# A change to a kernel

A Trainium2 kernel in Tile. Each change is traced through the code before it is run; then its result is given, and at the end why.

## The inputs

From the reference program:

~~~python
D_MODEL = 2048
BATCH = 1
SEQ = 128
DEPTH = 1
DEC_BATCH = 1
DEC_SEQ = 512
PAST_LEN = 128
GRID_W = 64
MIX_W = D_MODEL
GROUP_W = MIX_W // 4
POOL_WINDOWS = (2, 4, 8, 16)
POOL_CH = GROUP_W // len(POOL_WINDOWS)
LRU_W = GROUP_W
LRU_BLOCKS = 8
LRU_BLOCK_W = LRU_W // LRU_BLOCKS
LRU_CONV = 4
LRU_C = 8.0
CM_W = GROUP_W
CM_CONV = 31
NA_HEADS = 8
NA_HEAD_DIM = GROUP_W // NA_HEADS
NA_KH = 8
NA_KW = 16
Q_BLOCK = 128
D_FF = ((8 * D_MODEL // 3 + 255) // 256) * 256
N_MOD = 6
P_POOL = 0
P_LRU_X = P_POOL + GROUP_W
P_LRU_G = P_LRU_X + LRU_W
P_CM = P_LRU_G + LRU_W
P_QKV = P_CM + 2 * CM_W
D_IN = P_QKV + 3 * GROUP_W
EPS = 1e-6
NEG_INF = -1e30
kernel_name = 'hybrid_pool_lru_conv_natten_prefix_step'
~~~

The reference program's inputs, by name, type and shape:

~~~text
x_prompt: float32 [1, 128, 2048]
x_sample: float32 [1, 512, 2048]
cache_k: float32 [1, 1, 128, 8, 64]
cache_v: float32 [1, 1, 128, 8, 64]
state_lru: float32 [1, 1, 2, 512]
c: float32 [1, 2048]
c_ctx: float32 [2048]
w_ada: float32 [1, 2048, 12288]
b_ada: float32 [1, 12288]
g_pre_mix: float32 [1, 2048]
g_post_mix: float32 [1, 2048]
g_pre_ffn: float32 [1, 2048]
g_post_ffn: float32 [1, 2048]
w_in: float32 [1, 2048, 4096]
pool_w: float32 [1, 4, 128, 128]
pool_scale: float32 [1, 512]
lru_conv_w: float32 [1, 4, 512]
lru_conv_b: float32 [1, 512]
lru_gate_w: float32 [1, 2, 2, 8, 64, 64]
lru_gate_b: float32 [1, 2, 2, 512]
lru_lambda: float32 [1, 2, 512]
cm_dw_w: float32 [1, 31, 512]
cm_dw_b: float32 [1, 512]
cm_ln_g: float32 [1, 512]
cm_ln_b: float32 [1, 512]
cm_pw_w: float32 [1, 512, 512]
cm_pw_b: float32 [1, 512]
na_rpb: float32 [1, 8, 15, 31]
w_out: float32 [1, 2048, 2048]
ffn_w1: float32 [1, 2048, 5632]
ffn_w3: float32 [1, 2048, 5632]
ffn_w2: float32 [1, 5632, 2048]
~~~

## The kernel

This version passes the check below. Parts that the changes do not touch are left out, as marked.

~~~python
from contextlib import ExitStack
import concourse.bass as bass
import concourse.tile as tile
from concourse import mybir
from concourse._compat import with_exitstack
F32 = mybir.dt.float32
F32R = mybir.dt.float32r
AF = mybir.ActivationFunctionType
ALU = mybir.AluOpType
AX = mybir.AxisListType
P = 128
D = 2048
TP = 128
TS = 512
T = TP + TS
NT = T // P
# ... lines 17 to 24 stand in the diff
WINDOWS = (2, 4, 8, 16)
SEQS = ((0, TP), (TP, TS))
V_GPM, V_GPF, V_PS, V_LCW, V_LCB, V_LGB, V_LAM, V_H0 = 0, 16, 32, 36, 52, 56, 72, 80
V_DWW, V_DWB, V_LNG, V_LNB, V_PWB, V_BADA = 88, 212, 216, 220, 224, 228
NV = 228 + 96
def f32(ap):
    return ap.bitcast(F32)
class Stream:
    def __init__(self, nc, pools, part_pools):
        self.nc, self.pools, self.part_pools = nc, pools, part_pools
        self.items, self.pieces = [], []
        self.loaded = self.cut = self.at = 0
        self.ahead = 0
        self.out = {k: 0 for k in pools}
        self.part_out = [0] * len(part_pools)
        self.raw, self.parts = {}, {}
    def add(self, src, dims, split, where="raw"):
        j = len(self.items)
        self.items.append((src, dims, split, where))
        self.pieces += [(j, 0), (j, 1)] if split else [(j, None)]
# ... lines 45 to 57 left out
    def load(self):
        while self.loaded < len(self.items):
            src, dims, split, where = self.items[self.loaded]
            pool, most = self.pools[where]
            if self.out[where] >= most:
                return
            t = pool().tile([P, 1024], F32, tag="raw", name=f"raw{self.loaded}")
            self.nc.sync.dma_start(out=self.view(t, dims), in_=src)
            self.raw[self.loaded] = t
            self.out[where] += 1
            self.loaded += 1
    def cut_ahead(self, upto):
        while self.cut <= upto and self.cut < len(self.pieces):
            j, half = self.pieces[self.cut]
            if j >= self.loaded:
                return
            src, dims, split, where = self.items[j]
            if split:
# ... lines 76 to 82 left out
                hi = pool.tile([P, 512], F32R, tag="hi", name=f"hi{self.cut}")
                lo = pool.tile([P, 512], F32R, tag="lo", name=f"lo{self.cut}")
# ... lines 85 to 92 left out
    def take(self, hold=0):
        i = self.at
        for j in [j for j in self.parts if j < i - hold]:
            self.part_out[self.parts.pop(j)[2]] -= 1
        for j in [j for j in self.raw if not self.items[j][2] and j < self.pieces[i][0]]:
            self.raw.pop(j)
            self.out[self.items[j][3]] -= 1
        self.load()
        self.cut_ahead(i)
        self.load()
        self.cut_ahead(i + self.ahead)
        self.load()
        self.at += 1
        j, half = self.pieces[i]
        src, dims, split, where = self.items[j]
        if split:
            hi, lo, _ = self.parts[i]
            d = (dims[0] // 2,) + tuple(dims[1:])
            return self.view(hi, d), self.view(lo, d)
        return self.view(self.raw[j], dims)
@with_exitstack
def backbone(ctx: ExitStack, tc: tile.TileContext, a, outs):
    nc = tc.nc
# ... lines 116 to 126 stand in the diff
        return ps.tile([P, 512], F32, tag="b", name=name)
    def mm(out, lhsT, rhs, start, stop):
        nc.tensor.matmul(out=out, lhsT=lhsT, rhs=rhs, start=start, stop=stop)
    vec = const.tile([P, NV], F32, name="vec")
# ... lines 131 to 134 left out
    cs = const.tile([P, KD, 32], F32, name="cs")
    S1 = const.tile([P, KD, 2], F32, name="S1")
    H1 = const.tile([P, KD, 2], F32, name="H1")
    S2 = const.tile([P, KD, 2], F32, name="S2")
    H2 = const.tile([P, KD, 2], F32, name="H2")
    gm1 = const.tile([P, 512], F32, name="gm1")
    gm2 = const.tile([P, 512], F32, name="gm2")
# ... lines 142 to 151 stand in the diff
    pools = {}
    def scope(name, bufs=1, **kw):
        c = ExitStack()
        return c.enter_context(tc.tile_pool(name=name, bufs=bufs, **kw)), c
    def small(name):
        return smallp.tile([P, 1], F32, tag="r", name=name, bufs=12)
# ... lines 158 to 166 left out
    def rsqrt(r, v, t):
        for _ in rsqrt_steps(r, v, t):
            pass
    def token_sum(b, src, first, last):
        for t in range(NT):
            mm(b[:, t:t + 1], src[:, t * P:(t + 1) * P], ones, first, last)
    def spread(v, name):
        bs = [bank(name + "a"), bank(name + "b")]
        for t in range(NT):
            b, c = (bs[0], t) if t < 3 else (bs[1], t - 3)
            mm(b[:, c * P:(c + 1) * P], v[:, t:t + 1].to_broadcast([P, P]), ident, True, True)
        return bs
# ... lines 179 to 184 stand in the diff
            self.key = key
        def __gt__(self, n):
            return more[self.key] > n
    st = Stream(nc, {"raw": (lambda: rawp, 4), "ada": (lambda: pools["ada"], 5)},
                [(lambda: partp, 4), (lambda: pools["part"], Count("n"))])
    w_in, w_out, w1, w3, w2 = a["w_in"], a["w_out"], a["w1"], a["w3"], a["w2"]
# ... lines 191 to 197 stand in the diff
    for i in range(4):
        order += [("lx", i, 4 + i), ("lg", i, 8 + i)]
    for i in range(4):
        order += [("q", i, 20 + i), ("k", i, 24 + i), ("v", i, 28 + i)]
# ... lines 202 to 204 left out
    TAPS, WAIT, WAIT2 = 3, 3, 3
    N_KEPT = 8
    first_order = [order[n][2] for n in range(31, -1, -1)]
    def step(items, emit):
        for it in items:
            st.add(*it)
        return emit
    def add(pairs):
        return [step(items, emit) for items, emit in pairs]
    def merge(main, side, upto=None):
        upto = upto or len(main)
        out, j = [], 0
        for i, m in enumerate(main):
            out.append(m)
            e = min(len(side), (len(side) * (i + 1) + upto - 1) // upto)
            out += side[j:e]
            j = e
        return out + side[j:]
    fillers = []
    def advance(n=1):
        for _ in range(n):
            for f in list(fillers):
                try:
                    next(f)
                except StopIteration:
                    fillers.remove(f)
# ... lines 231 to 233 left out
    acc_bank = {}
    def ada_steps(m0, sub, dS, dH, vg, then=None):
        def one(k):
            def emit():
                g = st.take()
                if k == 0:
                    acc_bank[m0, sub] = bank(f"ada{m0}_{sub}")
                b = acc_bank[m0, sub]
                for j in range(4):
                    mm(b[32 * j:32 * j + 32, 0:256], cs[:, k, :],
                       g[:, j // 2, 256 * (j % 2):256 * (j % 2) + 256], k == 0, k == KD - 1)
                if k == KD - 1:
                    fillers.append(ada_end(m0, sub, dS, dH, vg, then))
            return [ada_item(m0, sub, k)], emit
        return [one(k) for k in range(KD)]
    def ada_end(m0, sub, dS, dH, vg, then):
        b = acc_bank.pop((m0, sub))
        t = rowp.tile([P, 512], F32, tag="row", name=f"am{m0}_{sub}")
        (nc.vector.tensor_copy if m0 == 0 else nc.scalar.copy)(t[:, 0:256], b[:, 0:256])
        yield
        pt = bank(f"at{m0}_{sub}")
# ... lines 255 to 257 left out
        ks = slice(4 * sub, 4 * sub + 4)
        for m, q0, dst in ((m0, 0, dH), (m0 + 1, 2, dS)):
            bias = vec[:, V_BADA + 16 * m + 4 * sub:V_BADA + 16 * m + 4 * sub + 4].rearrange(
                "p (j b o) -> p j b o", b=2, o=1)
            nc.vector.tensor_tensor(
                out=dst[:, ks, :].rearrange("p (j b) c -> p j b c", b=2),
                in0=pv[:, q0:q0 + 2, :, 0:2], in1=bias.to_broadcast([P, 2, 2, 2]), op=ALU.add)
# ... lines 265 to 267 left out
            in1=vec[:, vg + 4 * sub:vg + 4 * sub + 4].rearrange("p (k o) -> p k o", o=1).to_broadcast([P, 4, 2]),
            op=ALU.mult)
        if then is not None:
# ... lines 271 to 304 stand in the diff
    def gemm_b(b0, b1, hi, lo, ks, first, last):
        for kk, k in enumerate(ks):
            s0, s1 = first and kk == 0, last and kk == len(ks) - 1
            for w, r, x, y in ((hi, Rh, s0, False), (hi, Rl, False, False), (lo, Rh, False, s1)):
                if b0 is not None:
                    mm(b0[:, 0:XA], w[:, kk, :], r[k][:, 0:XA], x, y)
                if b1 is not None:
                    mm(b1[:, 0:T - XA], w[:, kk, :], r[k][:, XA:T], x, y)
    def sb(name):
        return pools["s"].tile([P, T], F32, tag="s", name=name)
# ... lines 315 to 320 left out
    def first_step(i):
        fs = first_order[2 * i:2 * i + 2]
        def emit(e):
            hi, lo = st.take()
            f = fs[e]
            b0, b1 = bank(f"w{f}a"), bank(f"w{f}b")
            gemm_b(b0, b1, hi[:, 0], lo[:, 0], range(KC0), True, True)
            t = sb(f"u{f}")
            nc.scalar.copy(t[:, 0:XA], b0[:, 0:XA])
            nc.scalar.copy(t[:, XA:T], b1[:, 0:T - XA])
            if 2 * i + e < 32 - N_KEPT:
                nc.gpsimd.dma_start(out=ud[f], in_=t)
            else:
                parts[f] = t
            advance()
        src = a["w_in"][i * 2:i * 2 + 2, :, 0:KC0, :].rearrange("f p k c -> p f k c")
# ... lines 337 to 340 left out
    def last_step(n):
        kind, i, f = order[n]
        def emit(g):
# ... lines 344 to 346 left out
            b0, b1 = acc_bank["w"]
            k0 = KC0 + 6 * g
            hi, lo = st.take()
            gemm_b(b0, b1, hi, lo, range(k0, k0 + 3), g == 0, False)
            advance()
            hi, lo = st.take()
# ... lines 353 to 390 left out
    def attention():
# ... lines 392 to 396 left out
        def pre(hp):
# ... lines 398 to 408 left out
            for t in range(4):
                c0, n = cols(t)
# ... lines 411 to 421 left out
            for t in range(4):
                c0, n = cols(t)
# ... lines 424 to 428 left out
            for t in range(4):
                c0, n = cols(t)
# ... lines 431 to 438 left out
        def score(hp, t):
# ... lines 440 to 442 left out
            for e in range(2):
# ... lines 444 to 446 left out
                else:
                    c0, n = cols(t)
# ... lines 449 to 455 left out
            if t == 4:
# ... lines 457 to 461 left out
                for b, pr, s4 in both:
                    nc.scalar.activation(out=pr[:, 0:P], in_=b[:, 0:P], func=AF.Exp, scale=0.125,
                                         bias=s4[:, 0:1], accum_out=s4[:, 1:2])
# ... lines 465 to 586 left out
                cm["sum"] = sb("cmsum")
            if i:
                nc.gpsimd.tensor_tensor(out=cm["sum"], in0=cm["sum"] if i > 1 else cm[0], in1=o, op=ALU.add)
# ... lines 590 to 628 left out
        for _ in range(2):
# ... lines 630 to 677 left out
    def lru():
# ... lines 679 to 705 left out
        def scan(d, i):
            a_, b_, m_ = ri.pop((i, 0)), ri.pop((i, 1)), ms_.pop(i)
# ... lines 708 to 725 left out
        for i in range(4):
# ... lines 727 to 733 left out
            for j, d in ((0, -2), (1, -1), (3, 1)):
                for s0, n in SEQS:
                    lo_, hi_ = max(0, -d), min(n, n - d)
# ... lines 737 to 797 left out
    xt = []
# ... lines 799 to 804 left out
        xt[k] = None
    def h_make(k):
        t = xt[k]
        for cond, s in ((0, slice(0, TP)), (1, slice(TP, T))):
# ... lines 809 to 832 left out
    wbank, mix, gbank = {}, {}, {}
    def wout_step(n, gi, ts):
        y0, kg = kgroups[gi]
        def emit():
            if gi == 0:
                for t in ts:
                    wbank[t] = bank(f"wo{n}_{t}")
            if gi == 5 and 0 in ts:
                gbank["G"] = pools["x"].tile([P, 512], F32, tag="g0", name=f"g0_{n}")
                gate_rows(0, 0, gbank["G"], slice(n * 512, n * 512 + 512))
            for kk in range(2):
                hi, lo = st.take()
                k = y0 + kk
                s0, s1 = gi == 0 and kk == 0, gi == 7 and kk == 1
                for t in ts:
                    tt = slice(t * P, (t + 1) * P)
                    mm(wbank[t], Rh[k][:, tt], hi[:, 0, :], s0, False)
                    mm(wbank[t], Rh[k][:, tt], lo[:, 0, :], False, False)
                    mm(wbank[t], Rl[k][:, tt], hi[:, 0, :], False, s1)
                    if s1:
                        b = wbank.pop(t)
                        cc = slice(n * 512, n * 512 + 512)
                        if t not in mix:
                            mix[t] = pools["x"].tile([P, D], F32, tag="mix", name=f"mix{t}", bufs=5)
                        jk = pools["x"].tile([P, 512], F32, tag="tm", name=f"jk{n}_{t}", bufs=3)
                        nc.scalar.activation(out=jk, in_=b, func=AF.Square, accum_out=ssq[:, t, n:n + 1])
                        g = gbank.pop("G") if t == 0 else gbank[1][:, cc]
                        nc.vector.tensor_tensor(out=mix[t][:, cc], in0=b, in1=g, op=ALU.mult)
                advance()
        return [(w_out[kg, n], (2, 512), True)], emit
    p_wo = [add([wout_step(0, gi, range(NT)) for gi in range(8)])]
# ... lines 864 to 906 stand in the diff
            b = wbank.pop(t)
            cc = slice(n * 512, n * 512 + 512)
            if c == 0:
                if t not in acc:
                    acc[t] = pools["x"].tile([P, D], F32, tag="acc", name=f"acc{t}", bufs=5)
                nc.scalar.copy(acc[t][:, cc], b)
            else:
                nc.vector.tensor_tensor(out=acc[t][:, cc], in0=b, in1=acc[t][:, cc], op=ALU.add)
            if last:
                jk = pools["x"].tile([P, 512], F32, tag="jk", name=f"jf{n}_{t}")
                nc.scalar.activation(out=jk, in_=acc[t][:, cc], func=AF.Square, accum_out=ssq[:, t, n:n + 1])
                g = G2[:, 0 if t == 0 else 1, cc]
                if n < 2:
                    (nc.gpsimd if n else nc.vector).tensor_tensor(out=acc[t][:, cc], in0=acc[t][:, cc], in1=g, op=ALU.mult)
                else:
                    gated[t, n] = tailp.tile([P, 512], F32, tag="gt", name=f"gt{n}_{t}", bufs=4)
                    (nc.gpsimd if n == 2 else nc.vector).tensor_tensor(out=gated[t, n], in0=acc[t][:, cc], in1=g, op=ALU.mult)
                if n == 3:
# ... lines 925 to 946 stand in the diff
                for t in range(NT):
                    for i in range(8):
                        if i % 4 == 0:
                            wbank[t] = bank(f"f2l_{i}_{t}")
# ... lines 951 to 957 stand in the diff
        nc.vector.tensor_scalar(out=e, in0=e, scalar1=1.0 / D, scalar2=EPS, op0=ALU.mult, op1=ALU.add)
        nc.vector.tensor_scalar(out=v, in0=ssq[:, t, 3:4], scalar1=1.0 / D, scalar2=e,
                                op0=ALU.mult, op1=ALU.add)
        rsqrt(rs, v, w)
        for n in (2, 3, 0, 1):
            cc = slice(n * 512, n * 512 + 512)
            o = acc[t][:, cc]
            if n == 0 or (n == 1 and t < NT - 1):
                nc.scalar.activation(out=o, in_=o, func=AF.Copy, scale=rs)
                nc.gpsimd.tensor_tensor(out=o, in0=o, in1=x2s[t][:, cc], op=ALU.add)
            else:
                nc.vector.scalar_tensor_tensor(out=o, in0=gated.pop((t, n)) if n >= 2 else o, scalar=rs,
                                               in1=x2s[t][:, cc], op0=ALU.mult, op1=ALU.add)
            if n % 2:
                cw = slice((n - 1) * 512, (n + 1) * 512)
                nc.sync.dma_start(out=y_all[t * P:(t + 1) * P, cw], in_=acc[t][:, cw])
    def rms_scale(t, n, name, at=0):
        v, r, w = small("v" + name), small("r" + name), small("w" + name)
        nc.vector.tensor_reduce(out=v, in_=ssq[:, t, at:at + n], axis=AX.X, op=ALU.add)
        nc.vector.tensor_scalar(out=v, in0=v, scalar1=1.0 / D, scalar2=EPS, op0=ALU.mult, op1=ALU.add)
        rsqrt(r, v, w)
# ... lines 979 to 1000 stand in the diff
    def decay():
        lam = vec[:, V_LAM:V_LAM + 8]
        z, s_, q_, p_, m_ = (sm[:, i, :] for i in range(5))
# ... lines 1004 to 1006 left out
        nc.scalar.activation(out=z, in_=z, func=AF.Exp, scale=-1.0)
        nc.vector.tensor_scalar(out=s_, in0=z, scalar1=2.0, scalar2=None, op0=ALU.add)
        yield
        nc.vector.reciprocal(out=s_, in_=s_)
        nc.vector.tensor_tensor(out=s_, in0=s_, in1=z, op=ALU.mult)
        yield
        nc.vector.tensor_tensor(out=q_, in0=s_, in1=s_, op=ALU.mult)
        nc.vector.tensor_scalar(out=p_, in0=q_, scalar1=1.0 / 17, scalar2=1.0 / 15, op0=ALU.mult, op1=ALU.add)
        yield
        for n in (13, 11, 9, 7, 5, 3, 1):
            nc.vector.tensor_tensor(out=p_, in0=p_, in1=q_, op=ALU.mult)
# ... lines 1018 to 1049 left out
    st.ahead = 12
# ... lines 1051 to 1053 left out
    ada_ctx.close()
    fillers += [mixers()]
    pool_f = pooling()
    for e, main in zip(p_c1, is_main):
        e()
        if main:
            advance()
            if ready.get(("v", 3)) and pool_f not in fillers and not ready.get("pool"):
                fillers.append(pool_f)
                ready["pool"] = True
    ready["w_in"] = True
    for i in range(4):
        put_f32(Y_LRU + i, y_lru.pop(i))
    run(p_wo[0][0:4])
    drain()
    for i in range(4):
# ... lines 1070 to 1077 stand in the diff
    run(p_wo[0][4:])
    run(p_wo[1])
    dgs, x_next = {}, {}
    def x_load(t, n):
        if t < NT:
            x = pools["x"].tile([P, 512], F32, tag="xt", name=f"xm{t}_{n}", bufs=4)
            nc.gpsimd.dma_start(out=x, in_=a["x"][t * P:(t + 1) * P, n * 512:(n + 1) * 512])
            x_next[t, n] = x
    def chain_a(t):
        xp = pools["x"]
        rs = rms_scale(t, 4, f"m{t}")
        for n in range(4):
            cc = slice(n * 512, n * 512 + 512)
            nc.vector.scalar_tensor_tensor(out=mix[t][:, cc], in0=mix[t][:, cc], scalar=rs, in1=x_next.pop((t, n)),
                                           op0=ALU.mult, op1=ALU.add)
            x_load(t + 1, n)
            if n == 1:
                yield
        nc.gpsimd.dma_start(out=x2d[t], in_=mix[t])
        for n in range(4):
            cc = slice(n * 512, n * 512 + 512)
            jk = xp.tile([P, 512], F32, tag="tm", name=f"jm{n}_{t}", bufs=3)
# ... lines 1100 to 1106 stand in the diff
    def chain_b(t):
        cond = 0 if t == 0 else 1
        xp = pools["x"]
        dg = dgs.pop(t)
        tt = slice(t * P, (t + 1) * P)
        for kq in range(4):
            b = bank(f"tp{t}_{kq}")
# ... lines 1114 to 1158 stand in the diff
        gate_rows(1, cond, G2[:, cond, :])
    x2s = []
    for t in range(NT):
        x = tailp.tile([P, D], F32, name=f"x2_{t}")
        nc.gpsimd.dma_start(out=x, in_=x2d[t])
# ... lines 1164 to 1174 stand in the diff
    + [x + i for i in range(3, -1, -1) for x in (8, 4)] + [x + i for i in range(3, -1, -1) for x in (16, 12)]
)
_CONST = {}
def _constants():
    import numpy as np
    if not _CONST:
        m = np.full((8, 16, 3, 32), -1e30, np.float32)
        for ty, t in enumerate((0, 1, 3)):
            for cl in range(16):
                s = min(max(16 * t + cl - 8, 0), 48) - (16 * t - 8)
                m[:, cl, ty, s:s + 16] = 0.0
        _CONST["cst"] = np.concatenate([np.eye(128, dtype=np.float32), m.reshape(128, 96)], axis=1)
        inv = np.zeros((4, 640), np.float32)
        for g, w in enumerate(WINDOWS):
            for s0, n in SEQS:
                pos = np.arange(n)
                lo, hi = np.clip(pos - w // 2, 0, n), np.clip(pos - w // 2 + w, 0, n)
                inv[g, s0:s0 + n] = 1.0 / (hi - lo)
        _CONST["inv"] = inv
    return _CONST
def _layout(x):
    import numpy as np
    A = {k: np.asarray(v) for k, v in x.items()}
    fm = lambda v, n: np.moveaxis(v.reshape(v.shape[:-1] + (n, 128)), -1, 0).reshape(128, -1)
    o = {}
    xa = np.concatenate([A["x_prompt"][0], A["x_sample"][0]], axis=0)
    o["x"] = xa
    o["xT"] = xa.T.reshape(16, 128, 640)
# ... lines 1203 to 1214 stand in the diff
    o["pw_w"] = A["cm_pw_w"][0]
    o["pool_w"] = A["pool_w"][0]
    gw = A["lru_gate_w"][0].reshape(4, 4, 2, 64, 64)
    bd = np.zeros((4, 4, 2, 64, 2, 64), np.float32)
    for e in range(2):
        bd[:, :, e, :, e, :] = gw[:, :, e]
    o["gate_w"] = bd.reshape(16, 128, 128).transpose(1, 0, 2)
    wide = np.zeros((8, 15, 48), np.float32)
    wide[:, :, 8:39] = A["na_rpb"][0]
    rp = np.stack([wide[:, :, 15 - cl:47 - cl] for cl in range(16)]).reshape(16, 8, 480)
    o["rpb"] = np.stack([rp[:, :, (7 - r) * 32:(7 - r) * 32 + 256] for r in range(8)]).reshape(128, 8, 256)
    ba = A["b_ada"][0]
    rows = np.zeros((2, 2, 128, 512), np.float32)
    for i, (m, g) in enumerate(((2, "g_post_mix"), (5, "g_post_ffn"))):
        rows[i, 0] = np.repeat(ba[m * 2048:(m + 1) * 2048].reshape(4, 512), 32, axis=0)
        rows[i, 1] = np.repeat(A[g][0].reshape(4, 512), 32, axis=0)
    o["rows"] = rows
# ... lines 1232 to 1241 left out
def kernel(**inputs):
# ... lines 1243 to 1252 left out
    for i, shape in enumerate(((T, D), (TP, 512), (TP, 512), (2, 512))):
        outs.append(nc.dram_tensor(f"out_{i}_dram", shape, F32, kind="ExternalOutput").ap())
# ... lines 1255 to 1260 left out
~~~

## The check

Each version is built for the chip and then run in the instruction-level simulator with its race detector on. The run must end, and the outputs must be finite and agree with the reference within bounds. A version can fail by a data race, a semaphore race, a deadlock, NaN or inf, wrong values, a read of memory that it has not written, or a refusal by the build. The simulator fills memory that was never written with NaN and refuses most reads of bytes that still belong to an earlier tile. Tile gives a tile its slot at its first write; tiles of one tag take their slots in the order in which the code first writes them, while other ready work may be reordered; a deadlock over slots is found when the kernel is built.

## Change 1, to the kernel above

~~~diff
--- before.py
+++ after.py
@@ -17,8 +17,10 @@
 KD = D // P
 KH = 4
 NFF = 44
-CF = 4
-NC = NFF // CF
+TH = T // 2
+KP = KD // 2
+CHUNKS = (8, 8, 8, 8, 8, 4)
+NC = len(CHUNKS)
 XA = 384
 EPS = 1e-6
 GW = 64
@@ -116,11 +118,14 @@
     y_all, o_k, o_v, o_st = outs
     pool = lambda name, bufs=1, **kw: ctx.enter_context(tc.tile_pool(name=name, bufs=bufs, **kw))
     const = pool("const")
-    rawp = pool("rawp", 4)
-    partp = pool("partp", 4)
-    rowp = pool("rowp", 2)
-    rctx = ExitStack()
-    resid = rctx.enter_context(tc.tile_pool(name="resid", bufs=1, side="right"))
+    smallp = pool("smallp")
+    wctx = ExitStack()
+    rawp = wctx.enter_context(tc.tile_pool(name="rawp", bufs=4))
+    partp = wctx.enter_context(tc.tile_pool(name="partp", bufs=4))
+    rowp = wctx.enter_context(tc.tile_pool(name="rowp", bufs=2))
+    rhctx, rlctx = ExitStack(), ExitStack()
+    rhp = rhctx.enter_context(tc.tile_pool(name="rhp", bufs=1, side="right"))
+    rlp = rlctx.enter_context(tc.tile_pool(name="rlp", bufs=1, side="right"))
     ps = pool("ps", 8, space=bass.MemoryType.PSUM)
     dram = pool("dram", 1, space=bass.MemoryType.DRAM)
     def bank(name):
@@ -142,10 +147,9 @@
     lc = const.tile([P, 2, 8], F32, name="lc")
     sm = const.tile([P, 8, 8], F32, name="sm")
     ssq = const.tile([P, NT, 8], F32, name="ssq")
-    smallp = pool("smallp")
     mask = cst[:, P:P + 96].rearrange("p (t j) -> p t j", t=3)
-    RhG = [resid.tile([P, 4, T], F32R, name=f"RhG{k}") for k in range(KD // 4)]
-    RlG = [resid.tile([P, 4, T], F32R, name=f"RlG{k}") for k in range(KD // 4)]
+    RhG = [rhp.tile([P, 4, T], F32R, name=f"RhG{k}") for k in range(KD // 4)]
+    RlG = [rlp.tile([P, 4, T], F32R, name=f"RlG{k}") for k in range(KD // 4)]
     Rh = [RhG[k // 4][:, k % 4, :] for k in range(KD)]
     Rl = [RlG[k // 4][:, k % 4, :] for k in range(KD)]
     HALF = (slice(0, XA), slice(XA, T))
@@ -179,6 +183,7 @@
     ud = dram.tile([32, P, T], F32, name="ud")
     x2d = dram.tile([NT, P, D], F32, name="x2d")
     gd = dram.tile([2, 2, D], F32, name="gd")
+    ggd = dram.tile([NFF // 2, P, 2, T], F32, name="ggd")
     more = {"n": 0}
     class Count:
         def __init__(self, key):
@@ -191,7 +196,7 @@
     def ada_item(m0, sub, k):
         return (a["w_mod"][m0 // 3, sub, k], (2, 512), False, "ada" if m0 == 0 else "raw")
     def gate_item(m, half, k):
-        return (a["w_gate"][m // 3, half, k], (1024,), False)
+        return (a["w_gate"][m // 3, half, k], (4, 256), False)
     order = []
     for i in range(4):
         order += [("ca", i, 12 + i), ("cg", i, 16 + i)]
@@ -271,34 +276,32 @@
             for k in range(4 * sub, 4 * sub + 4):
                 then(k)
                 yield
-    def gate_steps(m, dst, row, burst=KD):
+    def gate_steps(m, dst, row):
         def one(k, half):
+            cc = slice(half * 256, half * 256 + 256)
             def emit():
-                if k % burst == 0 and half == 0:
-                    acc_bank[m] = bank(f"gate{m}_{k}")
-                if k == (KD - 4 if burst == KD else 0) and half == 0:
-                    rws = [rowp.tile([P, 512], F32, tag="row", name=f"row{m}_{i}") for i in range(2)]
+                if k == 0:
+                    acc_bank[m] = bank(f"gate{m}_{half}")
+                if k == KD - 4:
+                    rws = [rowp.tile([P, 512], F32, tag="row", name=f"row{m}_{half}_{i}") for i in range(2)]
                     for i in range(2):
-                        nc.gpsimd.dma_start(out=rws[i], in_=a["rows"][row, i])
+                        nc.gpsimd.dma_start(out=rws[i][:, cc], in_=a["rows"][row, i, :, cc])
                     acc_bank[m, "rows"] = rws
                 b = acc_bank[m]
                 g = st.take()
-                for j in range(2):
-                    q = 2 * half + j
-                    mm(b[32 * q:32 * q + 32, :], cs[:, k, :], g[:, 512 * j:512 * j + 512],
-                       k % burst == 0, k % burst == burst - 1)
-                if k % burst == burst - 1 and half == 1:
+                for q in range(4):
+                    mm(b[32 * q:32 * q + 32, 0:256], cs[:, k, :], g[:, q, :], k == 0, k == KD - 1)
+                if k == KD - 1:
                     b = acc_bank.pop(m)
-                    rws = acc_bank[m, "rows"]
-                    nc.vector.tensor_tensor(out=dst, in0=b, in1=rws[0] if k < burst else dst, op=ALU.add)
-                    if k == KD - 1:
-                        nc.vector.tensor_tensor(out=dst, in0=dst, in1=rws[1], op=ALU.mult)
-                        acc_bank.pop((m, "rows"))
+                    rws = acc_bank.pop((m, "rows"))
+                    nc.vector.tensor_tensor(out=dst[:, cc], in0=b[:, 0:256], in1=rws[0][:, cc], op=ALU.add)
+                    nc.vector.tensor_tensor(out=dst[:, cc], in0=dst[:, cc], in1=rws[1][:, cc], op=ALU.mult)
+                    if half:
                         for cond in range(2):
                             nc.gpsimd.dma_start(out=gd[row, cond].rearrange("(q x) -> q x", q=4),
                                                 in_=dst[cond:P:32, :])
             return [gate_item(m, half, k)], emit
-        return [one(k, half) for k in range(KD) for half in range(2)]
+        return [one(k, half) for half in range(2) for k in range(KD)]
     u = {}
     parts = {}
     ready = {}
@@ -864,43 +867,161 @@
     p_wo.append(add([wout_step(1, gi, range(NT)) for gi in range(8)]))
     for ts in ((0, 1, 2), (3, 4)):
         p_wo.append(add([wout_step(n, gi, ts) for n in (2, 3) for gi in range(8)]))
-    gh, gl, acc, hb, late, gated = {}, {}, {}, {}, [], {}
-    def ff1_step(f, which, kh, part="XY"):
-        wsrc = w1 if which == 0 else w3
-        def emit():
-            key = f, which
-            if kh == 0:
-                b = hb.get(key, [None, None])
-                for i, p_ in enumerate("XY"):
-                    if p_ in part:
-                        b[i] = bank(f"h{which}_{f}{p_}")
-                hb[key] = b
-            b0, b1 = hb[key]
-            for h in range(2):
-                hi, lo = st.take()
-                k0 = kh * 8 + h * 4
-                gemm_b(b0 if "X" in part else None, b1 if "Y" in part else None, hi, lo,
-                       range(k0, k0 + 4), k0 == 0, k0 == 12)
-                advance(1)
-            if kh == 1 and "Y" in part:
-                hb.pop(key)
-                fp = pools["x"]
-                if which == 0:
-                    s = fp.tile([P, T], F32, tag="si", name=f"si{f}", bufs=2)
-                    nc.scalar.activation(out=s[:, 0:XA], in_=b0[:, 0:XA], func=AF.Silu)
-                    nc.scalar.activation(out=s[:, XA:T], in_=b1[:, 0:T - XA], func=AF.Silu)
-                    hb["s"] = s
-                else:
-                    s = hb["s"]
-                    nc.vector.tensor_tensor(out=s[:, 0:XA], in0=b0[:, 0:XA], in1=s[:, 0:XA], op=ALU.mult)
-                    nc.vector.tensor_tensor(out=s[:, XA:T], in0=b1[:, 0:T - XA], in1=s[:, XA:T], op=ALU.mult)
-                    gh[f] = fp.tile([P, T], F32R, tag="gh", name=f"gh{f}", bufs=6)
-                    gl[f] = fp.tile([P, T], F32R, tag="gl", name=f"gl{f}", bufs=6)
-                    nc.scalar.copy(gh[f], s)
-                    nc.vector.tensor_tensor(out=gl[f], in0=s, in1=f32(gh[f]), op=ALU.subtract)
-        return [(wsrc[f, :, kh * 8:kh * 8 + 8, :], (8, P), True)], emit
+    NP = 7
+    TOKENS = (((0, 0), (1, 1), ALU.add), ((0, 1), (1, 1), ALU.subtract), ((0, 0), None, None),
+              ((1, 0), (0, 0), ALU.subtract), ((0, 0), (0, 1), ALU.add), ((1, 1), None, None),
+              ((1, 0), (1, 1), ALU.add))
+    WEIGHTS = (((0, 0), (1, 1), ALU.add, False), ((1, 0), (1, 1), ALU.add, False), ((0, 1), (1, 1), ALU.subtract, False),
+               ((0, 1), (0, 0), ALU.add, True), ((1, 1), None, None, True), ((1, 0), (0, 0), ALU.subtract, True),
+               ((0, 0), None, None, True))
+    BLOCKS = ((0, 0), (1, 1), (1, 0), (0, 1))
+    ch, cl, hal = [None] * NP, [None] * NP, [None, None]
+    units = [(p, wh) for p in range(NFF // 2) for wh in range(2)]
+    raw, half, held, cs_, bk = {}, {}, {}, {}, {}
+    N_W, N_HI = 5, 3
+    room = {"w": 0, "hi": 0, "plain": 0, "most": 2, "extra": []}
+    at = {"load": 0}
+    def slot(name, dt=F32, tag="w", own=False):
+        if dt == F32 and room["extra"] and not own:
+            return room["extra"].pop(0), "extra"
+        most = N_W if tag == "w" else N_HI
+        if room[tag] >= most or (dt == F32 and room["plain"] >= room["most"]):
+            return None
+        room[tag] += 1
+        room["plain"] += dt == F32
+        return pools["w"].tile([P, KP, P], dt, tag=tag, name=name, bufs=most), ("plain" if dt == F32 else tag)
+    def give(got):
+        if got[1] == "extra":
+            room["extra"].append(got[0])
+        elif got[1] == "plain":
+            room["plain"] -= 1
+            room["w"] -= 1
+        else:
+            room[got[1]] -= 1
+    def load_weights(upto=None):
+        while at["load"] < min(4 * len(units), upto or 9999):
+            if upto is None and len(room["extra"]) + min(room["most"] - room["plain"], N_W - room["w"]) < 2:
+                return
+            u_, b_ = divmod(at["load"], 4)
+            p, wh = units[u_]
+            kf = BLOCKS[b_]
+            got = slot(f"B{kf[0] + 1}{kf[1] + 1}_{wh}_{p}", own=upto is not None and kf[1] == 0)
+            assert got is not None, "no room for a block"
+            nc.sync.dma_start(out=got[0], in_=(w1 if wh == 0 else w3)[p, kf[0], kf[1]])
+            raw[u_, kf] = got
+            at["load"] += 1
+    def weight_sum(s):
+        u_, i = divmod(s, NP)
+        x, y, op, last = WEIGHTS[i]
+        for kf in (x, y):
+            if kf is not None and (u_, kf) not in raw:
+                load_weights()
+                assert (u_, kf) in raw, ("no room for a block", s, room, list(raw))
+        bx = raw[u_, x]
+        t = bx
+        if y is not None:
+            if not last:
+                t = slot(f"t{i}_{u_}")
+                assert t is not None, "no room for a sum"
+            nc.vector.tensor_tensor(out=t[0], in0=bx[0], in1=raw[u_, y][0], op=op)
+        if last:
+            raw.pop((u_, x))
+        hi = slot(f"hi{i}_{u_}", F32R, "hi")
+        nc.scalar.copy(hi[0], t[0])
+        half[s] = (t, hi)
+    def weight_low(s):
+        t, hi = half.pop(s)
+        u_, i = divmod(s, NP)
+        lo = slot(f"lo{i}_{u_}", F32R)
+        assert lo is not None, "no room for a part"
+        nc.vector.tensor_tensor(out=lo[0], in0=t[0], in1=f32(hi[0]), op=ALU.subtract)
+        give(t)
+        held[s] = (hi, lo)
+    def product(s):
+        u_, i = divmod(s, NP)
+        hi, lo = held.pop(s)
+        b = bk[u_, i] = bank(f"m{i}_{u_}")
+        o = b[:, 0:TH]
+        for j in range(KP):
+            mm(o, hi[0][:, j, :], ch[i][:, j, :], j == 0, False)
+            mm(o, hi[0][:, j, :], cl[i][:, j, :], False, False)
+        for j in range(KP):
+            mm(o, lo[0][:, j, :], ch[i][:, j, :], False, j == KP - 1)
+        give(lo)
+        give(hi)
+    def gather(s):
+        u_, i = divmod(s, NP)
+        p, wh = units[u_]
+        c = cs_[wh]
+        c11, c12, c21, c22 = c[:, 0, 0:TH], c[:, 1, 0:TH], c[:, 0, TH:T], c[:, 1, TH:T]
+        b = bk.pop((u_, i))[:, 0:TH]
+        def plus(o):
+            nc.vector.tensor_tensor(out=o, in0=b, in1=o, op=ALU.add)
+        def minus(o):
+            nc.vector.scalar_tensor_tensor(out=o, in0=b, scalar=-1.0, in1=o, op0=ALU.mult, op1=ALU.add)
+        if i == 0:
+            nc.scalar.copy(c22, b)
+            nc.scalar.copy(c11, b)
+        elif i == 1:
+            plus(c11)
+        elif i == 2:
+            nc.scalar.copy(c12, b)
+            plus(c22)
+        elif i == 3:
+            plus(c22)
+        elif i == 4:
+            plus(c12)
+            minus(c11)
+        elif i == 5:
+            plus(c11)
+            nc.scalar.copy(c21, b)
+        else:
+            plus(c21)
+            minus(c22)
+            if wh == 0:
+                nc.scalar.activation(out=c, in_=c, func=AF.Silu)
+            else:
+                nc.vector.tensor_tensor(out=c, in0=c, in1=cs_[0], op=ALU.mult)
+                nc.gpsimd.dma_start(out=ggd[p], in_=c)
+    def token_sums(i):
+        x, y, op = TOKENS[i]
+        blk = lambda q, t, k: hal[t][:, 4 * q + k:4 * q + 4:2, :]
+        srcs = []
+        for q in range(4):
+            qs = slice(2 * q, 2 * q + 2)
+            src, got = blk(q, *x), None
+            if y is not None:
+                got = slot(f"ts{i}_{q}")
+                v = got[0].rearrange("p a b -> p (a b)")[:, 0:2 * TH].rearrange("p (a b) -> p a b", a=2)
+                nc.vector.tensor_tensor(out=v, in0=src, in1=blk(q, *y), op=op)
+                src = v
+            nc.scalar.copy(ch[i][:, qs, :], src)
+            srcs.append((qs, src, got))
+            if q:
+                token_low(i, *srcs[q - 1])
+        token_low(i, *srcs[3])
+    def token_low(i, qs, src, got):
+        nc.vector.tensor_tensor(out=cl[i][:, qs, :], in0=src, in1=f32(ch[i])[:, qs, :], op=ALU.subtract)
+        if got is not None:
+            give(got)
+    gh, gl, acc, late, gated = {}, {}, {}, [], {}
+    F0 = [sum(CHUNKS[:c]) for c in range(NC)]
+    def g_load(p):
+        if p < NFF // 2:
+            r = pools["x"].tile([P, 2, T], F32, tag="graw", name=f"graw{p}", bufs=2)
+            nc.gpsimd.dma_start(out=r, in_=ggd[p])
+            gh["raw", p] = r
+    def g_split(p):
+        r = gh.pop(("raw", p))
+        for e in range(2):
+            f = 2 * p + e
+            gh[f] = pools["g"].tile([P, T], F32R, tag="gh", name=f"gh{f}")
+            gl[f] = pools["g"].tile([P, T], F32R, tag="gl", name=f"gl{f}")
+            nc.scalar.copy(gh[f], r[:, e, :])
+            nc.vector.tensor_tensor(out=gl[f], in0=r[:, e, :], in1=f32(gh[f]), op=ALU.subtract)
     def ff2_step(c, n, kg):
         cc = slice(n * 512, n * 512 + 512)
+        cf = CHUNKS[c]
         last = c == NC - 1
         by_tile = last and n >= 2
         def evac(t, n):
@@ -925,22 +1046,22 @@
                     final(t)
         def part(t, kk, hi, lo):
             tt = slice(t * P, (t + 1) * P)
-            f = c * CF + kk
+            f = F0[c] + kk
             mm(wbank[t], gh[f][:, tt], hi[:, 0, :], kk == 0, False)
             mm(wbank[t], gh[f][:, tt], lo[:, 0, :], False, False)
-            mm(wbank[t], gl[f][:, tt], hi[:, 0, :], False, kk == 3)
+            mm(wbank[t], gl[f][:, tt], hi[:, 0, :], False, kk == cf - 1)
         def emit():
             for h in range(2):
                 kk = 2 * kg + h
                 if by_tile:
-                    late.append(st.take(hold=len(late)))
+                    late.append(st2.take(hold=len(late)))
                     continue
-                hi, lo = st.take()
+                hi, lo = st2.take()
                 for t in range(NT):
                     if kk == 0:
                         wbank[t] = bank(f"f2_{c}_{n}_{t}")
                     part(t, kk, hi, lo)
-                    if kk == 3:
+                    if kk == cf - 1:
                         evac(t, n)
                 advance(1)
             if len(late) == 8:
@@ -951,7 +1072,7 @@
                         part(t, i % 4, *late[i])
                         if i % 4 == 3:
                             evac(t, 2 + i // 4)
-        return [(w2[c * CF // 2 + kg, n], (2, 512), True)], emit
+        return [(w2[F0[c] // 2 + kg, n], (2, 512), True)], emit
     def final(t):
         e, v, rs, w = small(f"ef{t}"), small(f"vf{t}"), small(f"rf{t}"), small(f"wf{t}")
         nc.vector.tensor_reduce(out=e, in_=ssq[:, t, 0:3], axis=AX.X, op=ALU.add)
@@ -979,22 +1100,7 @@
         return r
     def gate_rows(row, cond, to, cols=slice(0, D)):
         nc.gpsimd.dma_start(out=to, in_=gd[row, cond:cond + 1, cols].to_broadcast([P, cols.stop - cols.start]))
-    XYF = [(0, 0), (0, 1), (1, 0), (1, 1)]
-    p_x = add([ff1_step(f, wh, kh, "X") for f, wh in XYF for kh in range(2)])
-    p_y = add([ff1_step(f, wh, kh, "Y") for f, wh in XYF for kh in range(2)])
-    ff = []
-    gate2 = gate_steps(5, gm2, 1, 2)
-    for c in range(NC + 1):
-        g1 = []
-        if c < NC:
-            for f in range(c * CF, c * CF + CF):
-                if f >= 2:
-                    g1 += [ff1_step(f, wh, kh) for wh in range(2) for kh in range(2)]
-        g2 = [] if c == 0 else [ff2_step(c - 1, n, kg) for n in range(4) for kg in range(2)]
-        if c < NC:
-            ff.append(add(g1[0:4] + g2 + merge(g1[4:], gate2[4 * c - 4:4 * c] if c else [])))
-        else:
-            ff.append(add(g2))
+    p_g2 = add(gate_steps(5, gm2, 1))
     def run(lst):
         for e in lst:
             e()
@@ -1070,8 +1176,8 @@
         put_f32(Y_ATT + i, y_att.pop(i))
     s_ctx.close()
     pools["x"], x_ctx = scope("xp")
-    pools["part"], part_ctx = scope("partx", 4)
-    more["n"] = 4
+    pools["part"], part_ctx = scope("partx", 3)
+    more["n"] = 3
     G = pools["x"].tile([P, D], F32, tag="G", name="G")
     gate_rows(0, 1, G)
     gbank[1] = G
@@ -1100,7 +1206,7 @@
             nc.scalar.activation(out=jk, in_=mix[t][:, cc], func=AF.Square, accum_out=ssq[:, t, 4 + n:5 + n])
         yield
         r2 = rms_scale(t, 4, f"n{t}", 4)
-        dg = xp.tile([P, P], F32, tag="dg", name=f"dg{t}", bufs=2)
+        dg = xp.tile([P, P], F32, tag="dg", name=f"dg{t}", bufs=5)
         nc.vector.tensor_scalar(out=dg, in0=ident, scalar1=r2, scalar2=None, op0=ALU.mult)
         dgs[t] = dg
         yield
@@ -1114,45 +1220,130 @@
             for j in range(4):
                 k = 4 * kq + j
                 mm(b[:, j * P:(j + 1) * P], mix[t][:, k * P:(k + 1) * P], dg, True, True)
-            tm = xp.tile([P, 512], F32, tag="tm", name=f"tm{t}_{kq}", bufs=3).rearrange("p (j c) -> p j c", j=4)
             for j in range(4):
                 k = 4 * kq + j
-                nc.scalar.activation(out=tm[:, j, :], in_=b[:, j * P:(j + 1) * P], func=AF.Identity,
-                                     scale=S2[:, k, cond:cond + 1], bias=H2[:, k, cond:cond + 1])
-            nc.vector.tensor_copy(RhG[kq][:, :, tt], tm)
-            (nc.gpsimd if kq % 2 else nc.vector).tensor_tensor(
-                out=RlG[kq][:, :, tt], in0=tm, in1=f32(RhG[kq][:, :, tt]), op=ALU.subtract)
+                for h in range(2):
+                    lo_, hi_ = max(t * P, h * TH), min((t + 1) * P, (h + 1) * TH)
+                    if lo_ < hi_:
+                        nc.scalar.activation(out=hal[h][:, k, lo_ - h * TH:hi_ - h * TH],
+                                             in_=b[:, j * P + lo_ - t * P:j * P + hi_ - t * P], func=AF.Identity,
+                                             scale=S2[:, k, cond:cond + 1], bias=H2[:, k, cond:cond + 1])
             yield
-    def chains(ts):
-        yield from chain_a(ts[0])
-        for _ in range(WAIT):
-            yield
-        for i, t in enumerate(ts):
-            if i + 1 < len(ts):
-                yield from chain_a(ts[i + 1])
-            elif len(ts) > 2:
-                for _ in range(WAIT2):
-                    yield
-            yield from chain_b(t)
+    def chains_a(ts):
+        for t in ts:
+            yield from chain_a(t)
+    def chains_ab():
+        for kind, t in ((0, 3), (1, 0), (1, 1), (0, 4), (1, 2), (1, 3), (1, 4)):
+            yield from (chain_b if kind else chain_a)(t)
     for n in range(4):
         x_load(0, n)
     run(p_wo[2])
     drain()
-    fillers.append(chains((0, 1, 2)))
+    fillers.append(chains_a((0, 1, 2)))
     run(p_wo[3])
     drain()
-    fillers.append(chains((3, 4)))
-    run(p_x[:-1])
-    more["n"] = 0
-    run(p_x[-1:])
+    rlctx.close()
+    rhctx.close()
+    h1p, h1_ctx = scope("h1p", side="right")
+    hal[1] = h1p.tile([P, KD, TH], F32, name="hb")
+    h0p, h0_ctx = scope("h0p", side="right")
+    hal[0] = h0p.tile([P, KD, TH], F32, name="ha")
+    fillers.append(chains_ab())
+    for e in p_g2:
+        e()
+        advance()
     drain()
     part_ctx.close()
     x_ctx.close()
+    wctx.close()
+    cpool, c_ctx = scope("cpool")
+    for i in range(NP - 2):
+        ch[i] = cpool.tile([P, KP, TH], F32R, name=f"ch{i}")
+        cl[i] = cpool.tile([P, KP, TH], F32R, name=f"cl{i}")
+    pools["w"], w_ctx = scope("wp")
+    cs_[0] = pools["w"].tile([P, 2, T], F32, name="c0")
+    ex, ex_ctx = scope("ex")
+    room["extra"] = [ex.tile([P, KP, P], F32, name=f"ex{i}") for i in range(5)]
+    n = NP * len(units)
+    def up(s_):
+        if s_ + 2 < n:
+            weight_sum(s_ + 2)
+        if s_:
+            gather(s_ - 1)
+        if s_ + 2 < n:
+            weight_low(s_ + 2)
+        product(s_)
+    load_weights(4)
+    token_sums(0)
+    weight_sum(0)
+    weight_low(0)
+    token_sums(1)
+    weight_sum(1)
+    weight_low(1)
+    for s_ in range(NP):
+        i = s_ + 2
+        if i == 5:
+            h0_ctx.close()
+            c5, c5_ctx = scope("c5", side="right")
+            ch[5] = c5.tile([P, KP, TH], F32R, name="ch5")
+            cl[5] = c5.tile([P, KP, TH], F32R, name="cl5")
+        if i == 6:
+            assert len(room["extra"]) == 5
+            room["extra"], room["most"] = [], 3
+            ex_ctx.close()
+            c6, c6_ctx = scope("c6")
+            ch[6] = c6.tile([P, KP, TH], F32R, name="ch6")
+            cl[6] = c6.tile([P, KP, TH], F32R, name="cl6")
+        if i < NP:
+            token_sums(i)
+        if i == 6:
+            room["most"] = 2
+            hv = hal[1].rearrange("p a b -> p (a b)")
+            cs_[1] = hv[:, 0:2 * T].rearrange("p (a b) -> p a b", a=2)
+            room["extra"] = [hv[:, 2 * T + x * KP * P:2 * T + (x + 1) * KP * P].rearrange("p (a b) -> p a b", a=KP)
+                             for x in range(3)]
+        up(s_)
+        if i >= 6:
+            load_weights()
+    for s_ in range(NP, n):
+        up(s_)
+        load_weights()
+    gather(n - 1)
+    c6_ctx.close()
+    w_ctx.close()
+    c_ctx.close()
+    c5_ctx.close()
+    h1_ctx.close()
+    raw2, raw2_ctx = scope("raw2", 4)
+    part2, part2_ctx = scope("part2", 4)
     pools["x"], f_ctx = scope("fp")
-    run(p_y)
-    for c in range(NC):
-        run(ff[c])
-    rctx.close()
+    pools["g"], g_ctx = scope("gp", 16, side="right")
+    st2 = Stream(nc, {"raw": (lambda: raw2, 4)}, [(lambda: part2, 4), (lambda: pools["part"], Count("n"))])
+    st = st2
+    ff = [add([ff2_step(c, n, kg) for n in range(4) for kg in range(CHUNKS[c] // 2)]) for c in range(NC)]
+    st2.ahead = 4
+    st2.load()
+    more["n"] = 0
+    g_load(0)
+    g_load(1)
+    for p in range(CHUNKS[0] // 2):
+        g_split(p)
+        g_load(p + 2)
+    for c in range(NC - 1):
+        todo = list(range(F0[c + 1] // 2, (F0[c + 1] + CHUNKS[c + 1]) // 2)) if c + 1 < NC - 1 else []
+        for i, e in enumerate(ff[c]):
+            e()
+            if todo and i % 3 == 2:
+                p = todo.pop(0)
+                g_split(p)
+                g_load(p + 2)
+        for f in range(F0[c], F0[c] + CHUNKS[c]):
+            gh.pop(f), gl.pop(f)
+    g_ctx.close()
+    pools["g"], g_ctx = scope("gq", 4)
+    for p in range(F0[NC - 1] // 2, NFF // 2):
+        g_split(p)
+        g_load(p + 2)
     tailp, t_ctx = scope("tailp", side="right")
     G2 = tailp.tile([P, 2, D], F32, name="G2")
     for cond in range(2):
@@ -1164,11 +1355,14 @@
         x2s.append(x)
     pools["part"], part_ctx = scope("partx2", 4, side="right")
     more["n"] = 4
-    run(ff[NC])
+    run(ff[NC - 1])
     more["n"] = 0
     part_ctx.close()
     t_ctx.close()
+    g_ctx.close()
     f_ctx.close()
+    part2_ctx.close()
+    raw2_ctx.close()
     ms.__exit__(None, None, None)
 _IN_ORDER = (
     [3, 2, 1, 0] + [x + i for i in range(3, -1, -1) for x in (28, 24, 20)]
@@ -1203,12 +1397,13 @@
     o["ct"] = np.stack([A["c_ctx"], A["c"][0]], axis=-1).reshape(16, 128, 2).transpose(1, 0, 2).reshape(128, 32)
     wa = A["w_ada"][0].reshape(16, 128, 6, 2048)
     o["w_mod"] = wa[:, :, [0, 1, 3, 4]].reshape(16, 128, 2, 2, 4, 512).transpose(2, 4, 0, 1, 3, 5)
-    o["w_gate"] = wa[:, :, [2, 5]].reshape(16, 128, 2, 2, 1024).transpose(2, 3, 0, 1, 4)
+    o["w_gate"] = wa[:, :, [2, 5]].reshape(16, 128, 2, 4, 2, 256).transpose(2, 4, 0, 1, 3, 5)
     o["w_in"] = A["w_in"][0].reshape(16, 128, 32, 128).transpose(2, 1, 0, 3)[_IN_ORDER]
     cut = lambda w: w.reshape(-1, 2, 128, 4, 512).transpose(0, 3, 2, 1, 4)
     o["w_out"] = cut(A["w_out"][0])
-    o["w1"] = A["ffn_w1"][0].reshape(16, 128, 44, 128).transpose(2, 1, 0, 3)
-    o["w3"] = A["ffn_w3"][0].reshape(16, 128, 44, 128).transpose(2, 1, 0, 3)
+    blocks = lambda w: w.reshape(8, 2, 128, 22, 2, 128).transpose(3, 1, 4, 2, 0, 5)
+    o["w1"] = blocks(A["ffn_w1"][0])
+    o["w3"] = blocks(A["ffn_w3"][0])
     o["w2"] = cut(A["ffn_w2"][0])
     o["ck"] = A["cache_k"][0, 0].reshape(128, 512).T
     o["cv"] = A["cache_v"][0, 0].reshape(128, 512)
~~~

### Trace

1. The hunks, in order.
- Constants: `CF` goes; `TH=320`, `KP=8`, `CHUNKS=(8,8,8,8,8,4)`, `NC=6`.
- Pools: `smallp` moves up; `rawp`, `partp`, `rowp` become closable; `resid` splits into `rhp` and `rlp`, right side.
- DRAM `ggd[22,P,2,T]`; gate items become `(4,256)`.
- `gate_steps`: half outermost, columns 0:256 of a bank, row DMAs of `cc`.
- `ff1_step` is replaced by a seven-product scheme (`slot`, `give`, `weight_sum`, `weight_low`, `product`, `gather`, `token_sums`), tags `w` and `hi`.
- `g_load`/`g_split`; `ff2_step` takes `CHUNKS` and `st2`.
- `partx` 3, `dg` bufs 5, `chain_b` writes `hal`.
- New phase order and pool scopes; host layouts of `w_gate`, `w1`, `w3`.

2. Gate layout. `reshape(16,128,2,4,2,256).transpose(2,4,0,1,3,5)` gives [m, half, k, p, q, 256], so `a["w_gate"][m//3, half, k]` is [128,4,256]. Block q, half h holds columns 512q+256h. The matmul fills rows 32q..32q+31, and the result goes to `dst[:, cc]` with `rws[0][:, cc]`, the same columns. Each quadrant has its own start at k=0. By the Trainium skill's PSUM page, the start clears the bank for the written quadrant only, so four quadrant groups do not clear one another. `gd` is written only when `half` is 1, when both halves of `dst` exist. Could an `ada_end` tile meet both `row` slots taken? The placement of the earlier gate steps is in left-out lines, and the row tiles' release needs the gate matmuls, the DMAs and the two VectorE operations that read `rws`. No cycle is visible.

3. Algebra. With A[t][k] tokens and B[k][f] weights, the tables give m0=(A00+A11)(B00+B11), m1=(A01−A11)(B10+B11), m2=A00(B01−B11), m3=(A10−A00)(B01+B00), m4=(A00+A01)B11, m5=A11(B10−B00), m6=(A10+A11)B00. `gather` forms c11=m0+m1−m4+m5, c12=m2+m4, c21=m5+m6, c22=m0+m2+m3−m6. Expanding c11: A00B00+A01B10. The other three are Strassen's sums too. Each of c11, c12, c21, c22 is first touched by a `scalar.copy`, before any `plus` or `minus`.

4. In-place sums. i=3 overwrites B01 (last use was i=2). i=4 reads B11 after its uses at 0, 1, 2. i=5 overwrites B10 (last use i=1). i=6 uses B00, still intact. The `last` flags match the final uses.

5. Indices. `blocks` gives [pair, k parity, f parity, p, j, 128], with contraction chunk 2j+k. `blk` takes `4*q+k:4*q+4:2`, chunks 4q+k and 4q+k+2, stored at j=2q, 2q+1: chunk 2j+k again. `c[:, f, tokens]` goes to `ggd[p]`, and `g_split` reads f=2p+e. `w2[F0[c]//2+kg, n]` holds rows of f=F0[c]+2kg and the next one. These agree.

6. `hal` coverage. t=2 spans tokens 256..383: h=0 writes 256..319 from bank columns 0..63, h=1 writes 0..63 from columns 64..127. t=0,1 fill h=0 up to 255, t=3,4 fill h=1 from 64. Every column is written. `dgs[0..2]` come from `chains_a`; `chains_ab` makes 3 before use and 4 before (1,4). Five `dg` and five `mix` buffers are enough.

7. Slot counters, w/hi/plain/extra. `load_weights(4)`: B00 own, B11 extra, B10 own, B01 extra, giving 2/0/2/3. Token sums use at most 2 extras at once. After sums 0 and 1: 4/2/2/3.
- s=0: sum 2 takes hi 3, lo makes w=5, the product returns 4/2/2/3.
- s=1: B01 is freed, extra 4. s=2: B11 freed, extra 5.
- s=3: B10 freed: 3/2/1/5.
- s=4: `assert len(room["extra"]) == 5` holds. With `most` 3, `token_sums(6)` peaks at w=5, plain=3. Then most=2, extra 3; B00 freed and product 4 leaves 2/2/0/3. Loading puts unit 1's B00, B11, B10 in extras and B01 in a plain slot: 3/2/1/0.

8. Steady state. s=5, 6, 7: a sum makes plain 2, w 4, lo makes w 5, then back to 3/2/1/0. s=8 frees plain B01: w=2, plain 0, and `0+min(2,3)` is not below 2, so B00 of unit 2 loads. s=9, 10, 11 each free an extra and load B11, B10, B01. Unit 2 thus has only B00 plain. s=12..14 again peak at w=5. s=15..17 free extras and load B00, B11, B10; s=18 frees the plain B00 and loads B01, which is unit 1's state. The cycle is two units long, no assert fires, and no tag exceeds 5 or 3 live tiles. Each released tile's last access precedes the next first write in the code, so no slot cycle arises. The last units only load less.

9. `hal[1]` reuse. Views: 1280+3·1024=4352 of 5120 floats. The last read of the token values is `token_sums(6)`; `token_sums(5)` and `(6)` read only t=1, so closing `h0_ctx` before i=5 is sound. The views belong to one tile, whose write-after-read order Tile tracks. `cs_[1]` is first written by `gather(7)`.

10. Space, product phase, per partition. `cpool` 102400, `w`+`hi`+`c0` 20480+12288+5120, `ex` 20480, `h1`+`h0` 40960: 201728. The printed constants (with `cst` at its host width of 224 floats) and `small` come to about 9760, total 211488. The SBUF page gives about 208 KiB usable, 212992. Left-out constants have about 1500 bytes. `c5` replaces `h0` and `c6` replaces `ex`, each 20480 for 20480. Tight but fitting on the printed lines.

11. Space, `xp` phase: 68096 for `xp`, `partx` 12288, raw/part/row 36864, `rhp`+`rlp` 81920, constants 9760: 208928. It fits; a fourth `partx` buffer would have given 213024, which explains the 3. The final phase is near 198176.

12. Scope order. Left: part, x, then `wctx`; later c6, w, c; finally gq, fp, part2, raw2. Right: `rlp` before `rhp`, h0 before c5, c5 before h1, gp before tailp. All close last-opened first.

13. Second phase. Chunk 0 takes 8 `gh`; chunk c+1 adds 8 while c is live: 16 of 16. Four pairs split at i=2, 5, 8, 11 of 16 steps. Pairs 20 and 21 stay in `graw`'s two slots until `gq` is open. The last chunk has 4 f, so `kk == cf - 1`, `i % 4` and eight held parts (4+4 slots) agree.

14. Operands. `product` writes 320 fp32 columns, 1280 bytes, in one bank. Both operands are F32R written by ScalarE or VectorE. GpSimd touches no PSUM in the new code, and each new VectorE gather has one PSUM input. `st2` repeats tile names such as `raw0`, `hi16`; whether names must differ is builder behaviour not shown.

15. Weighing. No fault was found on the printed lines. The riskiest access is the reuse of `hal[1]` as `cs_[1]` and block buffers, closed by its placement after `token_sums(6)`. The residual risks are the narrow space margin and repeated names. The forecast is a pass.

Verdict before the run: it passes the check (chance of passing: 80 in 100).

### Result

The version passed the check. It also gave the right result on a Trainium2 chip.

## Why change 1 passed

A near version deadlocked:

~~~text
DeadlockException: Deadlock detected!
Tile dg2_9079 (needed by I-9080, InstTensorScalarPtr from kernel.py::1212) is waiting for a slot of tag 'dg' of pool 'xp' (bufs=2); all of that tag's slots are held by dg0_8923, dg1_9000.
Tile raw284_9095 (needed by I-9096, InstDMACopy from kernel.py::67) is waiting for a slot of tag 'raw' of pool 'rawp' (bufs=4); all of that tag's slots are held by raw280_8904, raw281_8956, raw282_9006, raw283_9060.
Tile xm4_0_9340 (needed by I-9341, InstDMACopy from kernel.py::1192) is waiting for a slot of tag 'xt' of pool 'xp' (bufs=4); all of that tag's slots are held by xm3_0_9026, xm3_1_9029, xm3_2_9042, xm3_3_9045.
[cut]
~~~

From that version to this one:

~~~diff
--- before.py
+++ after.py
@@ -941,12 +941,8 @@
         u_, i = divmod(s, NP)
         hi, lo = held.pop(s)
-        on = i in (1, 3)
-        if on:
-            b = bk[u_, i - 1]
-        else:
-            b = bk[u_, i] = bank(f"m{i}_{u_}")
+        b = bk[u_, i] = bank(f"m{i}_{u_}")
         o = b[:, 0:TH]
         for j in range(KP):
-            mm(o, hi[0][:, j, :], ch[i][:, j, :], not on and j == 0, False)
+            mm(o, hi[0][:, j, :], ch[i][:, j, :], j == 0, False)
             mm(o, hi[0][:, j, :], cl[i][:, j, :], False, False)
         for j in range(KP):
@@ -959,5 +955,5 @@
         c = cs_[wh]
         c11, c12, c21, c22 = c[:, 0, 0:TH], c[:, 1, 0:TH], c[:, 0, TH:T], c[:, 1, TH:T]
-        b = (bk[u_, 0] if i == 0 else bk[u_, 2] if i == 2 else bk.pop((u_, i - 1 if i in (1, 3) else i)))[:, 0:TH]
+        b = bk.pop((u_, i))[:, 0:TH]
         def plus(o):
             nc.vector.tensor_tensor(out=o, in0=b, in1=o, op=ALU.add)
@@ -966,8 +962,10 @@
         if i == 0:
             nc.scalar.copy(c22, b)
+            nc.scalar.copy(c11, b)
         elif i == 1:
-            nc.scalar.copy(c11, b)
+            plus(c11)
         elif i == 2:
             nc.scalar.copy(c12, b)
+            plus(c22)
         elif i == 3:
             plus(c22)
@@ -1179,6 +1177,6 @@
     s_ctx.close()
     pools["x"], x_ctx = scope("xp")
-    pools["part"], part_ctx = scope("partx", 4)
-    more["n"] = 4
+    pools["part"], part_ctx = scope("partx", 3)
+    more["n"] = 3
     G = pools["x"].tile([P, D], F32, tag="G", name="G")
     gate_rows(0, 1, G)
@@ -1209,5 +1207,5 @@
         yield
         r2 = rms_scale(t, 4, f"n{t}", 4)
-        dg = xp.tile([P, P], F32, tag="dg", name=f"dg{t}", bufs=2)
+        dg = xp.tile([P, P], F32, tag="dg", name=f"dg{t}", bufs=5)
         nc.vector.tensor_scalar(out=dg, in0=ident, scalar1=r2, scalar2=None, op0=ALU.mult)
         dgs[t] = dg
~~~

The easiest place to break was the life of the `dg` tiles. `fillers.append(chains_a((0, 1, 2)))` builds `dg0`, `dg1` and `dg2` before any `chain_b` reads one. `chains_ab` then builds `dg3` before its first `(1, 0)`. Four tiles are therefore live at once. After `chain_b(0)` and `chain_b(1)`, `dg4` makes three. `bufs=5` covers this.

The near version had `bufs=2`. The message names exactly that: `dg2` waits for tag `dg`, held by `dg0` and `dg1`. Their readers are the matmuls with `dg` in `chain_b`, which write PSUM banks; under `tc.manual_schedule()` TensorE issues them only after the output-projection matmuls of `p_wo[3]`. Those output-projection matmuls over `Rh` and `Rl` need weight parts whose VectorE subtract is written behind the blocked `dg2`. The waits on `raw284` and `xm4_0` are likely consequences; the message does not print the whole cycle. The deciding rule, that a tile waits until a slot of its tag is released, comes from the message.

The three added `dg` slots cost 1536 bytes per partition. Dropping `partx` from 4 to 3 gives back 4096. With five `dg` and four `partx` buffers, the trace's total would be 213024 against about 212,800, about 200 bytes over; that combination was not run, and some constants are left out.

The trace in hindsight. The forecast was right. Step 6 decided the slot question: three `dg` tiles come from `chains_a`, and "`chains_ab` makes 3 before use and 4 before (1,4)", a peak of four in five slots. Its reason stands, though step 15 ranked the `hal[1]` reuse as riskier. The recounts agree: 201728 and 211488 in step 10, 208928 in step 11, the slot cycle in steps 7 and 8, and 16 `gh` tiles in step 13. Steps 10 and 11 rested on left-out constants, step 2 on left-out gate placement, and step 14 on unseen builder behaviour over repeated names. The pass settles the space and name doubts for the build, and no deadlock arose from the gate rows.

To carry over. When a change makes several producers of a tag run before its first consumer, count the live tiles across both generators and compare the peak with that tag's `bufs`. Check also whether the consumer is issued only after the blocked work.
